# Trunk with gated LRU and SSD mixers, then stick-breaking attention

A Trainium2 kernel in Tile, and a series of changes to it. Each change is traced through the code, then its result is given.

The kernel runs a first layer with a gated linear recurrence and a state-space mixer over 17 row tiles, then a stick-breaking attention layer over 8 pairs of heads, then an output projection with a final norm. The operands of the projections are split into a high and a low part, and `mm3` sums three products per contraction block in PSUM. In the attention layer the generator `proj(p)` writes the k, v, q and gate blocks of a pair, while `attn(p)` writes its score, scan, transpose and value steps. `advance` moves the projection stream 1.75 calls per attention step, and the gates on `done` hold it back where a buffer is still to be read. Tile sets the semaphores and hands out the slots: in this layer five for `qt`, four for `sg`, one for the PSUM tag `acc`.

## The inputs

The reference program's inputs, by name, type and shape:

~~~text
x: float32 [1, 2048, 1024]
meta: float32 [16, 1024]
even_norm: float32 [1, 1024]
even_w_in: float32 [1, 1024, 4624]
lru_conv_w: float32 [1, 4, 1024]
lru_conv_b: float32 [1, 1024]
lru_w_a: float32 [1, 4, 256, 256]
lru_b_a: float32 [1, 1024]
lru_w_x: float32 [1, 4, 256, 256]
lru_b_x: float32 [1, 1024]
lru_lambda: float32 [1, 1024]
ssd_conv_w: float32 [1, 4, 1536]
ssd_conv_b: float32 [1, 1536]
ssd_dt_bias: float32 [1, 16]
ssd_a_log: float32 [1, 16]
ssd_d: float32 [1, 16]
ssd_norm: float32 [1, 1024]
even_w_out: float32 [1, 2048, 1024]
odd_norm: float32 [1, 1024]
odd_w_in: float32 [1, 1024, 4096]
odd_w_out: float32 [1, 1024, 1024]
final_norm: float32 [1024]
~~~

## The kernel

This version passes the check below. Parts that the changes do not touch are left out, as marked.

~~~python
from contextlib import ExitStack
import concourse.bass as bass
import concourse.tile as tile
from concourse import mybir
from concourse.masks import make_identity
from concourse._compat import with_exitstack
F32 = mybir.dt.float32
F32R = mybir.dt.float32r
F16 = mybir.dt.float16
I32 = mybir.dt.int32
AF = mybir.ActivationFunctionType
ALU = mybir.AluOpType
AX = mybir.AxisListType
PSUM = bass.MemoryType.PSUM
DRAM = bass.MemoryType.DRAM
P = 128
D = 1024
KT = 8
NM = 16
SEQ = 2048
L = NM + SEQ
EPS = 1e-6
HEADS = 16
EXP_MASK = 0x7F800000
TILES = [(0, NM)] + [(NM + P * i, P) for i in range(SEQ // P)]
NT = len(TILES)
CHUNKS = [(0, 412), (412, 412), (824, 412), (1236, 412), (1648, 416)]
CW = 416
@with_exitstack
def trunk_kernel(ctx: ExitStack, tc: tile.TileContext, a: dict, out: bass.AP, stop=None):
    nc = tc.nc
    V, S, G, T = nc.vector, nc.scalar, nc.gpsimd, nc.tensor
    def pool(name, bufs=1, side="left", space=None, stack=None):
        kw = dict(name=name, bufs=bufs, reuse_waits="tile")
        if space is not None:
            kw["space"] = space
        if side == "right":
            kw["side"] = "right"
        return (stack or ctx).enter_context(tc.tile_pool(**kw))
# ... lines 40 to 48 left out
    ya_d = dram.tile([2, P, KT, L], F16, name="ya_d")
    xbc_d = dram.tile([P, 12, L], F32, name="xbc_d")
    z_d = dram.tile([L, D], F32, name="z_d")
    ac_d = dram.tile([HEADS, NT, P], F32, name="ac_d")
    h1_d = dram.tile([L, D], F32, name="h1_d")
    o_d = dram.tile([P, KT, SEQ], F32, name="o_d")
    ident = const.tile([P, P], F32, name="ident")
    make_identity(nc, ident)
    ones = const.tile([P, P], F32, name="ones")
    V.memset(ones, 1.0)
    tri = const.tile([P, P], F32, name="tri")
    G.affine_select(out=tri, in_=ones, pattern=[[1, P]], compare_op=ALU.is_ge,
                    fill=0.0, base=0, channel_multiplier=-1)
    nhalf = const.tile([P, 1], F32, name="nhalf")
    V.memset(nhalf, -0.5)
    uh = slab.tile([P, KT, L], F16, name="uh")
    ul = slab.tile([P, KT, L], F16, name="ul")
    def rows(t):
        t0, n = TILES[t]
        return meta if t == 0 else x[0, t0 - NM:t0 - NM + n, :]
    def pow2_floor(dst, src):
        V.tensor_scalar(out=dst, in0=src, scalar1=1e-30, scalar2=None, op0=ALU.max)
        V.tensor_scalar(out=dst.bitcast(I32), in0=dst.bitcast(I32), scalar1=EXP_MASK,
                        scalar2=None, op0=ALU.bitwise_and)
    def rstd_of(ss, n, width, k=1.0):
        r = small.tile([P, 1], F32, name="rstd")
        V.tensor_scalar(out=r[:n], in0=ss[:n], scalar1=1.0 / (width * k * k),
                        scalar2=EPS / (k * k), op0=ALU.mult, op1=ALU.add)
        G.tensor_tensor(out=r[:n], in0=r[:n], in1=nhalf[:n], op=ALU.pow)
        return r
    def scaled_gain(p, src, name):
        row = p.tile([P, D], F32, name=name)
        nc.sync.dma_start(out=row, in_=src.rearrange("(o n) -> o n", o=1).to_broadcast([P, D]))
        m = small.tile([P, 1], F32, name="gm")
        V.tensor_reduce(out=m, in_=row, op=ALU.max, axis=AX.X, apply_absolute_value=True)
        p2 = small.tile([P, 1], F32, name="gp")
        pow2_floor(p2, m)
        r = small.tile([P, 1], F32, name="gr")
        V.reciprocal(out=r, in_=p2)
        V.tensor_scalar(out=row, in0=row, scalar1=r, scalar2=512.0, op0=ALU.mult, op1=ALU.mult)
        inv = const.tile([P, 1], F32, name=name + "_inv")
        V.tensor_scalar(out=inv, in0=p2, scalar1=1.0 / 512.0, scalar2=None, op0=ALU.mult)
        return row, inv
    def split_transposed(src, n, hi, lo, k0, c0, ps_pool, tag="tr"):
        tr = ps_pool.tile([P, 4, P], F32, name=tag, bufs=2)
        for k in range(4):
            T.transpose(tr[:, k, :n], src[:n, k * P:(k + 1) * P], ident[:n, :n])
        S.activation(out=hi[:, k0:k0 + 4, c0:c0 + n], in_=tr[:, :, :n], func=AF.Copy)
        V.tensor_tensor(out=lo[:, k0:k0 + 4, c0:c0 + n], in0=tr[:, :, :n],
                        in1=hi[:, k0:k0 + 4, c0:c0 + n], op=ALU.subtract)
    class WPrep:
        def __init__(self, wp, ps_pool, inv_u, width, groups):
            self.wp, self.ps, self.inv_u, self.width = wp, ps_pool, inv_u, width
            self.groups, self.raws, self.ready = groups, {}, {}
        def load(self, i):
            if i >= len(self.groups):
                return
            src = self.groups[i]
            n = src.shape[1]
            raw = self.wp.tile([P, KT, self.width], F32, name="wraw", bufs=2)
            nc.sync.dma_start(out=raw[:, :, :n], in_=src.rearrange("(k p) c -> p k c", p=P))
            self.raws[i] = raw, n
        def scale(self, i):
# ... lines 112 to 114 left out
            m = small.tile([P, 1], F32, name="wm")
            V.tensor_reduce(out=m, in_=raw[:, :, :n], op=ALU.max, axis=AX.XY, apply_absolute_value=True)
            ps = self.ps.tile([P, 1], F32, name="wps", tag="misc")
            T.matmul(ps, ones, m, start=True, stop=True)
            p2 = small.tile([P, 1], F32, name="wp2")
            pow2_floor(p2, ps)
            s = small.tile([P, 1], F32, name="ws")
            V.reciprocal(out=s, in_=p2)
            V.tensor_scalar(out=s, in0=s, scalar1=16384.0, scalar2=None, op0=ALU.mult)
            c = small.tile([P, 1], F32, name="wc", bufs=4)
# ... lines 125 to 127 left out
        def split(self, i):
            if i >= len(self.groups):
                return
            raw, n = self.raws.pop(i)
            s, c = self.ready[i]
            hi = self.wp.tile([P, KT, self.width], F16, name="whi", bufs=2)
            lo = self.wp.tile([P, KT, self.width], F16, name="wlo", bufs=2)
            S.activation(out=hi[:, :, :n], in_=raw[:, :, :n], func=AF.Copy, scale=s)
            V.scalar_tensor_tensor(out=lo[:, :, :n], in0=raw[:, :, :n], scalar=s, in1=hi[:, :, :n],
                                   op0=ALU.mult, op1=ALU.subtract)
            self.ready[i] = hi, lo, c
        def take(self, i):
            return self.ready.pop(i)
    def mm3(ps, lhs, rhs, nk, start=True, stop=True):
        lh, ll = lhs
        rh, rl = rhs
        for k in range(nk):
            T.matmul(ps, lh(k), rh(k), start=start and k == 0, stop=False)
            T.matmul(ps, lh(k), rl(k), start=False, stop=False)
            T.matmul(ps, ll(k), rh(k), start=False, stop=stop and k == nk - 1)
    def softplus(p, xin, dst, n, rows_=P):
        shape = list(xin.shape)
        t = [p.tile([P] + shape[1:], F32, name=f"sp{n}{i}") for i in range(3)]
# ... lines 151 to 163 left out
    prm = const.tile([P, KT, 9], F32, name="prm")
    scv = const.tile([P, 12, 5], F32, name="scv")
    nsp = const.tile([P, KT], F32, name="nsp")
    psp = const.tile([P, KT], F32, name="psp")
    ysc = const.tile([P, 2 * KT], F32, name="ysc")
    da = const.tile([P, NT, HEADS], F32, name="da")
    dtt = const.tile([P, NT, HEADS], F32, name="dtt")
    act = const.tile([P, NT, HEADS], F32, name="act")
    eac = const.tile([P, NT, HEADS], F32, name="eac")
    ela = const.tile([P, NT, HEADS], F32, name="ela")
    dst_ = const.tile([P, NT, HEADS], F32, name="dst_")
    dsk = const.tile([P, HEADS], F32, name="dsk")
    sA = ctx.enter_context(ExitStack())
    wp = pool("wp", stack=sA)
    with ExitStack() as s0:
# ... lines 179 to 182 left out
        for t in range(NT):
            t0, n = TILES[t]
            xt = p0.tile([P, D], F32, name="xt")
            nc.sync.dma_start(out=xt[:n], in_=rows(t))
            jk = p0.tile([P, D], F32, name="jk", bufs=2)
            ss = small.tile([P, 1], F32, name="ss")
# ... lines 189 to 194 left out
        pr = p01.tile([9, D], F32, name="pr")
# ... lines 196 to 199 left out
        pq = p01.tile([5, 1536], F32, name="pq")
        nc.sync.dma_start(out=pq[0:4], in_=a["ssd_conv_w"][0])
        nc.sync.dma_start(out=pq[4:5], in_=a["ssd_conv_b"])
        tp = q0.tile([P, KT, 9], F32, name="tp", tag="prm", bufs=1)
# ... lines 204 to 206 left out
        tq = q0.tile([P, 12, 5], F32, name="tq", tag="prm", bufs=1)
# ... lines 208 to 210 left out
        nl = p01.tile([P, KT], F32, name="nl")
# ... lines 212 to 217 left out
    def step(n=1):
        for _ in range(n):
            if bg:
                bg.pop(0)()
# ... lines 222 to 232 left out
    def feature_chunk(hi, lo, h, c0, n):
        ps = psA.tile([P, CW], F32, name="acc", bufs=5)
        mm3(ps[:, :n],
            (lambda k: hi[:, k, h * P:(h + 1) * P], lambda k: lo[:, k, h * P:(h + 1) * P]),
            (lambda k: uh[:, k, c0:c0 + n], lambda k: ul[:, k, c0:c0 + n]), KT)
        return ps
    def conv_block(p, ps, c0, n, cvec, wv, bv, wlast, xprev, dst, defer):
        xin = p.tile([P, 3 + CW], F32, name="xin", bufs=3)
# ... lines 241 to 259 left out
    dps = psA.tile([P, NT, HEADS], F32, name="dps", tag="misc")
# ... lines 261 to 265 left out
    with ExitStack() as sd:
        pd = pool("pd", side="right", stack=sd)
        db = pd.tile([P, HEADS], F32, name="db")
        al = pd.tile([P, HEADS], F32, name="al")
# ... lines 270 to 275 left out
        for r0, ts_ in ((NM, slice(0, 1)), (P, slice(1, NT))):
            nn = ts_.stop - ts_.start
            xx = pd.tile([P, nn, HEADS], F32, name="xx%d" % nn)[:r0]
# ... lines 279 to 285 left out
        cps = psA.tile([P, NT * HEADS], F32, name="cps", tag="misc")
        T.matmul(cps, tri, daf, start=True, stop=True)
        lps = psA.tile([P, NT * HEADS], F32, name="lps", tag="misc")
# ... lines 289 to 297 left out
        for q in range(0, NT, 4):
            m = min(4, NT - q)
            aps = psA.tile([HEADS, 4, P], F32, name="aps", tag="misc")
            for i in range(m):
                T.matmul(aps[:, i, :], da[:, q + i, :], tri, start=True, stop=True)
            asb = pd.tile([HEADS, 4, P], F32, name="asb")
# ... lines 304 to 306 left out
    with ExitStack() as sl:
        lr = pool("lr", bufs=1, side="right", stack=sl)
        for j in range(4):
            hi, lo, c = ready.pop(gi)
            lx = []
            for h in range(2):
                kt = 2 * j + h
                wl = small.tile([P, 1], F32, name="wl")
                V.tensor_scalar(out=wl, in0=prm[:, kt, 3:4], scalar1=c, scalar2=None, op0=ALU.mult)
                lxt = lr.tile([P, L], F32, name="lx", bufs=2)
# ... lines 317 to 331 left out
            for nm in ("lru_w_a", "lru_w_x"):
                graw = lr.tile([P, 2, 256], F32, name="graw", bufs=1)
                nc.sync.dma_start(out=graw, in_=a[nm][0, j].rearrange("(k p) c -> p k c", p=P))
                gh = lr.tile([P, 2, 256], F32R, name="gh", bufs=2)
                gl = lr.tile([P, 2, 256], F32R, name="gl", bufs=2)
# ... lines 337 to 339 left out
            R = [lr.tile([P, L], F32, name="R", bufs=2) for _ in range(2)]
            I = [lr.tile([P, L], F32, name="I", bufs=2) for _ in range(2)]
            H = [lr.tile([P, L], F32, name="H", bufs=2) for _ in range(2)]
            for ci, (c0, n) in enumerate(CHUNKS):
                xh = lr.tile([P, 2, CW], F32R, name="xh", bufs=2)
                xl = lr.tile([P, 2, CW], F32R, name="xl", bufs=2)
# ... lines 346 to 349 left out
                for h in range(2):
                    kt = 2 * j + h
                    for w, dst, bi in ((gw[0], R, 5), (gw[1], I, 6)):
                        ps = psA.tile([P, CW], F32, name="acc", bufs=5)
# ... lines 354 to 360 left out
            def chain(h, kt, R, I, H):
                q = lr.tile([P, L // 2], F32, name="q", bufs=1)
# ... lines 363 to 382 left out
            for h in range(2):
                kt = 2 * j + h
                for ci, (c0, n) in enumerate(CHUNKS):
                    ps = feature_chunk(hi, lo, h, c0, n)
                    sg = lr.tile([P, CW], F32, name="sg", bufs=2)
# ... lines 388 to 393 left out
                m = small.tile([P, 1], F32, name="ym")
                V.tensor_reduce(out=m, in_=H[h], op=ALU.max, axis=AX.X, apply_absolute_value=True)
                p2 = small.tile([P, 1], F32, name="yp")
                pow2_floor(p2, m)
                s = small.tile([P, 1], F32, name="ysx")
# ... lines 399 to 411 left out
    with ExitStack() as sx:
        xb = pool("xb", bufs=1, stack=sx)
        for j in range(6):
            hi, lo, c = ready.pop(gi)
            for h in range(2):
                b = 2 * j + h
                wl = small.tile([P, 1], F32, name="wl")
                V.tensor_scalar(out=wl, in0=scv[:, b, 3:4], scalar1=c, scalar2=None, op0=ALU.mult)
                cv = xb.tile([P, L], F32, name="cv", bufs=2)
# ... lines 421 to 431 left out
        woh = wo.tile([P, 16, D], F16, name="woh")
        wol = wo.tile([P, 16, D], F16, name="wol")
        wmx = small.tile([P, 16], F32, name="wmx")
        def wo_pass1(k):
            wr = xb.tile([P, D], F32, name="wr", bufs=3)
            nc.sync.dma_start(out=wr, in_=w_out0[k * P:(k + 1) * P, :])
            V.tensor_scalar(out=wr, in0=wr, scalar1=ysc[:, k:k + 1], scalar2=None, op0=ALU.mult)
            V.tensor_reduce(out=wmx[:, k:k + 1], in_=wr, op=ALU.max, axis=AX.X, apply_absolute_value=True)
        wst = const.tile([P, 16], F32, name="wst")
        woc = const.tile([P, 1], F32, name="woc")
        def wo_scale():
            m = small.tile([P, 1], F32, name="wm")
            V.tensor_reduce(out=m, in_=wmx, op=ALU.max, axis=AX.X)
            ps = psA.tile([P, 1], F32, name="wps", tag="misc")
            T.matmul(ps, ones, m, start=True, stop=True)
            p2 = small.tile([P, 1], F32, name="wp2")
            pow2_floor(p2, ps)
            s = small.tile([P, 1], F32, name="ws")
            V.reciprocal(out=s, in_=p2)
            V.tensor_scalar(out=wst, in0=ysc, scalar1=s, scalar2=16384.0, op0=ALU.mult, op1=ALU.mult)
            V.tensor_scalar(out=woc, in0=p2, scalar1=1.0 / 16384.0, scalar2=None, op0=ALU.mult)
        def wo_pass2(k):
            wr = xb.tile([P, D], F32, name="wr", bufs=3)
            nc.sync.dma_start(out=wr, in_=w_out0[k * P:(k + 1) * P, :])
            S.activation(out=woh[:, k, :], in_=wr, func=AF.Copy, scale=wst[:, k:k + 1])
            V.scalar_tensor_tensor(out=wol[:, k, :], in0=wr, scalar=wst[:, k:k + 1], in1=woh[:, k, :],
                                   op0=ALU.mult, op1=ALU.subtract)
        bg.extend([lambda k=k: wo_pass1(k) for k in range(16)])
        bg.append(wo_scale)
        bg.extend([lambda k=k: wo_pass2(k) for k in range(16)])
        for j in range(4):
            hi, lo, c = ready.pop(gi)
            for t in range(NT):
                t0, n = TILES[t]
                ps = psA.tile([P, CW], F32, name="acc", bufs=5)
                mm3(ps[:n, :256],
                    (lambda k: uh[:, k, t0:t0 + n], lambda k: ul[:, k, t0:t0 + n]),
                    (lambda k: hi[:, k, :], lambda k: lo[:, k, :]), KT)
                zt = xb.tile([P, 256], F32, name="zt", bufs=3)
                S.activation(out=zt[:n], in_=ps[:n, :256], func=AF.Silu, scale=c[:n])
                G.dma_start(out=z_d[t0:t0 + n, 256 * j:256 * j + 256], in_=zt[:n])
                if t == 8:
                    prep_scale(gi + 1)
                    prep_split(gi + 1)
                    prep_load(gi + 2)
                step(1)
            gi += 1
        while bg:
            step()
    sA.close()
    with ExitStack() as sb:
        pb = pool("pb", bufs=2, stack=sb)
        pb1 = pool("pb1", bufs=1, stack=sb)
        qb = pool("qb", bufs=1, space=PSUM, stack=sb)
        g1row, inv1 = scaled_gain(pb1, a["odd_norm"][0], "g1")
        stt = []
        for g in range(2):
            st = pb1.tile([P, 512], F32, name="st%d" % g)
            V.memset(st, 0.0)
            stt.append(st)
        jk = pb1.tile([P, D], F16, name="jkb")
        def bc(ap, n, m):
            return ap[:n].unsqueeze(2).to_broadcast([n, m, 64])
        def v3(ap):
            return ap.rearrange("p (h d) -> p h d", d=64)
        B = {}
        def loads_a(t):
            t0, n = TILES[t]
            b = B[t] = {}
            b["xs"] = pb.tile([P, 12, P], F32, name="xs", bufs=2)
            nc.sync.dma_start(out=b["xs"][:, :, :n], in_=xbc_d[:, :, t0:t0 + n])
            b["acr"] = []
            for g in range(2):
                acr = pb.tile([P, 8, P], F32, name="acr", bufs=3)
                nc.sync.dma_start(out=acr[:n, :, :n],
                                  in_=ac_d[8 * g:8 * g + 8, t, :n].unsqueeze(0).to_broadcast([n, 8, n]))
                b["acr"].append(acr)
        def load_z(t):
            t0, n = TILES[t]
            b = B[t]
            b["sz"] = pb.tile([P, D], F32, name="sz", bufs=1)
            nc.sync.dma_start(out=b["sz"][:n], in_=z_d[t0:t0 + n, :])
        def load_y(t):
            t0, n = TILES[t]
            b = B[t]
            b["ya"] = pb.tile([P, 2, KT, P], F16, name="ya", bufs=1)
            nc.sync.dma_start(out=b["ya"][:, 0, :, :n], in_=ya_d[0, :, :, t0:t0 + n])
            nc.sync.dma_start(out=b["ya"][:, 1, :, :n], in_=ya_d[1, :, :, t0:t0 + n])
        def load_h(t):
            t0, n = TILES[t]
            b = B[t]
            b["h"] = pb.tile([P, D], F32, name="h", bufs=1)
            nc.sync.dma_start(out=b["h"][:n], in_=rows(t))
        def s1(t):
# ... lines 526 to 528 left out
            gps = qb.tile([P, 2, P], F32, name="gps", tag="gb")
            for g in range(2):
                T.matmul(gps[:n, g, :n], xs[:, 8 + g, :n], xs[:, 10 + g, :n], start=True, stop=True)
            gm = pb1.tile([P, 2, P], F32, name="gmk")
            V.tensor_tensor(out=gm[:n, :, :n], in0=gps[:n, :, :n],
                            in1=tri[:n, :n].unsqueeze(1).to_broadcast([n, 2, n]), op=ALU.mult)
            bps = qb.tile([P, 2, P], F32, name="bps", tag="gb")
            for g in range(2):
                T.transpose(bps[:n, g, :], xs[:, 8 + g, :n], ident)
            bt = b["bt"] = pb1.tile([P, 2, P], F32, name="bt")
            S.activation(out=bt[:n], in_=bps[:n], func=AF.Copy)
            X = b["X"] = pb1.tile([P, D], F32, name="X")
            for k0 in (0, 4):
                xps = qb.tile([P, 512], F32, name="tr", bufs=2)
                for k in range(4):
                    T.transpose(xps[:n, k * P:(k + 1) * P], xs[:, k0 + k, :n], ident)
                S.activation(out=X[:n, k0 * P:k0 * P + 512], in_=xps[:n], func=AF.Copy)
            xd = b["xd"] = pb1.tile([P, D], F32, name="xd")
            xe = b["xe"] = pb1.tile([P, D], F32, name="xe")
# ... lines 548 to 550 left out
            for g in range(2):
                acr = b["acr"][g]
                for e in range(8):
                    hh = 8 * g + e
                    V.tensor_scalar(out=acr[:n, e, :n], in0=acr[:n, e, :n], scalar1=act[:n, t, hh:hh + 1],
                                    scalar2=0.0, op0=ALU.subtract, op1=ALU.min)
                S.activation(out=acr[:n, :, :n], in_=acr[:n, :, :n], func=AF.Exp)
                V.tensor_tensor(out=acr[:n, :, :n], in0=acr[:n, :, :n],
                                in1=gm[:n, g, :n].unsqueeze(1).to_broadcast([n, 8, n]), op=ALU.mult)
            b["y"] = pb1.tile([P, D], F32, name="y")
        def s2(t, g):
            t0, n = TILES[t]
            b = B[t]
            gs = slice(512 * g, 512 * g + 512)
            hs = slice(8 * g, 8 * g + 8)
            st = stt[g]
            yo = qb.tile([P, 512], F32, name="sac", bufs=3)
            T.matmul(yo[:n], b["xs"][:, 10 + g, :n], st, start=True, stop=True)
            yd = qb.tile([P, 512], F32, name="sac", bufs=3)
            for e in range(8):
                T.matmul(yd[:n, 64 * e:64 * e + 64], b["acr"][g][:n, e, :n],
                         b["xd"][:n, 512 * g + 64 * e:512 * g + 64 * e + 64], start=True, stop=True)
            dsp = qb.tile([P, 512], F32, name="sac", bufs=3)
            T.matmul(dsp, b["bt"][:n, g, :], b["xe"][:n, gs], start=True, stop=True)
            y = b["y"][:n, gs]
            G.tensor_tensor(out=v3(st), in0=v3(st), in1=bc(ela[:, t, hs], P, 8), op=ALU.mult)
            V.tensor_tensor(out=v3(y), in0=v3(yo[:n]), in1=bc(eac[:, t, hs], n, 8), op=ALU.mult)
            V.tensor_tensor(out=y, in0=y, in1=yd[:n], op=ALU.add)
            V.tensor_tensor(out=st, in0=st, in1=dsp, op=ALU.add)
            V.tensor_tensor(out=y, in0=y, in1=b["X"][:n, gs], op=ALU.add)
            V.tensor_tensor(out=y, in0=y, in1=b["sz"][:n, gs], op=ALU.mult)
            ss = small.tile([P, 1], F32, name="ssb")
            S.activation(out=jk[:n, gs], in_=y, func=AF.Square, accum_out=ss[:n])
            r = rstd_of(ss, n, 512, 1024.0)
            S.activation(out=y, in_=y, func=AF.Copy, scale=r[:n])
        def s3(t):
            t0, n = TILES[t]
            b = B[t]
            b["yb"] = pb1.tile([P, 2, KT, P], F16, name="yb")
            for k0 in (0, 4):
                split_transposed(b["y"][:, k0 * P:k0 * P + 512], n, b["yb"][:, 0], b["yb"][:, 1], k0, 0, qb)
        def o_part(t, part):
            t0, n = TILES[t]
            b = B[t]
            if part == 0:
                b["ops"] = [qb.tile([P, 512], F32, name="ops%d" % h) for h in range(2)]
            y = b["ya"] if part == 0 else b["yb"]
            for h in range(2):
                hs = slice(512 * h, 512 * h + 512)
                mm3(b["ops"][h][:n],
                    (lambda k: y[:, 0, k, :n], lambda k: y[:, 1, k, :n]),
                    (lambda k: woh[:, 8 * part + k, hs], lambda k: wol[:, 8 * part + k, hs]),
                    KT, start=part == 0, stop=part == 1)
        def o_done(t):
# ... lines 605 to 612 left out
            ss = small.tile([P, 1], F32, name="ssu")
# ... lines 614 to 617 left out
        def u_part(t):
            t0, n = TILES[t]
            for k0 in (0, 4):
                split_transposed(B[t]["h"][:, k0 * P:k0 * P + 512], n, uh, ul, k0, t0, qb)
            del B[t]
# ... lines 623 to 648 left out
    if stop == "B":
        for nm, t in (("ya", ya_d), ("xbc", xbc_d), ("z", z_d), ("h1", h1_d), ("ac", ac_d)):
            if "dbg_" + nm in a:
                nc.sync.dma_start(out=a["dbg_" + nm], in_=t)
        nc.sync.dma_start(out=a["dbg_uh"], in_=uh)
        nc.sync.dma_start(out=a["dbg_ul"], in_=ul)
        return
    with ExitStack() as sc:
        wp1 = pool("wp1", stack=sc)
        pc = pool("pc", stack=sc)
        qc = pool("qc", space=PSUM, stack=sc)
        onehot = pc.tile([P, 528], F32, name="onehot")
        V.memset(onehot[:, 0:400], 0.0)
        V.tensor_copy(out=onehot[:, 400:528], in_=ident)
        zero = pc.tile([P, 1], F32, name="zero")
        V.memset(zero, 0.0)
        class PSWrap:
            def tile(self, shape, dt, name=None, tag=None):
                return qc.tile(shape, dt, name=name, tag="acc")
        groups = []
        for p in range(8):
            for i in (1, 2, 0, 3):
                groups.append(w_in1[:, D * i + P * p:D * i + P * p + P])
        prep = WPrep(wp1, PSWrap(), inv1, P, groups)
        DN = 2.0 ** -16
        pairs = {}
        done = {-1: 4}
        def split_ps(ps, shape, hname, lname, bufs=2):
            h = pc.tile([P] + shape, F16, name=hname, bufs=bufs)
            l = pc.tile([P] + shape, F16, name=lname, bufs=bufs)
            S.activation(out=h, in_=ps, func=AF.Copy, scale=DN)
            V.scalar_tensor_tensor(out=l, in0=ps, scalar=DN, in1=h, op0=ALU.mult, op1=ALU.subtract)
            return h, l
        def proj(p):
            yield lambda: p < 2 or done[p - 2] == 4
            d = pairs[p] = {"q": {}, "g": {}}
            gi = 4 * p
            if p == 0:
                prep.load(0)
                prep.load(1)
                prep.scale(0)
                prep.split(0)
            def ahead(i, stage):
                if stage == 0:
                    prep.load(i + 1)
                elif stage == 1:
                    prep.scale(i)
                else:
                    prep.split(i)
            d["k"] = kk = pc.tile([P, 2, L], F16, name="kk", bufs=2)
            def fchunk(hi, lo, c0, n, res):
                ps = qc.tile([P, 512], F32, name="acc")
                res.append(ps)
                for k0 in range(0, KT, 2):
                    mm3(ps[:, :n], (lambda k: hi[:, k0 + k, :], lambda k: lo[:, k0 + k, :]),
                        (lambda k: uh[:, k0 + k, c0:c0 + n], lambda k: ul[:, k0 + k, c0:c0 + n]), 2,
                        start=k0 == 0, stop=k0 == KT - 2)
                    yield
            hi, lo, ck = prep.take(gi)
            for ci, (c0, n) in enumerate(CHUNKS):
                res = []
                yield from fchunk(hi, lo, c0, n, res)
                h, l = split_ps(res[0][:, :n], [n], "sth", "stl")
                nc.sync.dma_start(out=kk[0:64, 0, c0:c0 + n], in_=h[0:64])
                nc.sync.dma_start(out=kk[64:P, 0, c0:c0 + n], in_=l[0:64])
                nc.sync.dma_start(out=kk[0:64, 1, c0:c0 + n], in_=l[64:P])
                nc.sync.dma_start(out=kk[64:P, 1, c0:c0 + n], in_=h[64:P])
                if ci < 3:
                    ahead(gi + 1, ci)
                yield
            hi, lo, cv = prep.take(gi + 1)
            d["v"] = vv = pc.tile([P, 2, NT, P], F16, name="vv", bufs=2)
            co = pc.tile([P, 1], F32, name="co", bufs=2)
            V.tensor_scalar(out=co, in0=cv, scalar1=2.0, scalar2=None, op0=ALU.mult)
            d["co"] = co
            for gix, tg in enumerate(([0], [1, 2, 3, 4], [5, 6, 7, 8], [9, 10, 11, 12], [13, 14, 15, 16])):
                ps = qc.tile([P, 4, P], F32, name="acc")
                for ti, t in enumerate(tg):
                    t0, n = TILES[t]
                    mm3(ps[:n, ti, :],
                        (lambda k: uh[:, k, t0:t0 + n], lambda k: ul[:, k, t0:t0 + n]),
                        (lambda k: hi[:, k, :], lambda k: lo[:, k, :]), KT)
                    yield
                vh, vl = vv[:n, 0, tg[0]:tg[-1] + 1, :], vv[:n, 1, tg[0]:tg[-1] + 1, :]
                S.activation(out=vh, in_=ps[:n, :len(tg), :], func=AF.Copy, scale=DN)
                V.scalar_tensor_tensor(out=vl, in0=ps[:n, :len(tg), :], scalar=DN, in1=vh,
                                       op0=ALU.mult, op1=ALU.subtract)
                if gix < 3:
                    ahead(gi + 2, gix)
                yield
            hi, lo, cq = prep.take(gi + 2)
            cz = pc.tile([P, 1], F32, name="cz", bufs=2)
            V.tensor_scalar(out=cz, in0=ck, scalar1=cq, scalar2=2.0 ** 29, op0=ALU.mult, op1=ALU.mult)
            ncz = pc.tile([P, 1], F32, name="ncz", bufs=2)
            V.tensor_scalar(out=ncz, in0=cz, scalar1=-1.0, scalar2=None, op0=ALU.mult)
            d["cz"], d["ncz"] = cz, ncz
            for ci in range(4):
                c0 = NM + 512 * ci
                yield lambda: done[p - 1] >= ci
                res = []
                yield from fchunk(hi, lo, c0, 512, res)
                h = pc.tile([P, 512], F16, name="sth", bufs=2)
                qt = pc.tile([P, 3, 512], F16, name="qt", bufs=5)
                S.activation(out=h, in_=res[0], func=AF.Copy, scale=DN)
                V.scalar_tensor_tensor(out=qt[:, 2, :], in0=res[0], scalar=DN, in1=h,
                                       op0=ALU.mult, op1=ALU.subtract)
                for hd in range(2):
                    for s0 in (0, 64):
                        nc.sync.dma_start(out=qt[s0:s0 + 64, hd, :], in_=h[64 * hd:64 * hd + 64])
                d["q"][ci] = qt
                if ci < 3:
                    ahead(gi + 3, ci)
                yield
            d["ready"] = True
            hi, lo, cg = prep.take(gi + 3)
            for ci in range(4):
                c0 = NM + 512 * ci
                yield lambda: done[p - 1] >= ci + 1
                res = []
                yield from fchunk(hi, lo, c0, 512, res)
                sg = pc.tile([P, 512], F32, name="sg", bufs=4)
                S.activation(out=sg, in_=res[0], func=AF.Sigmoid, scale=cg)
                V.scalar_tensor_tensor(out=sg, in0=res[0], scalar=cg, in1=sg, op0=ALU.mult, op1=ALU.mult)
                d["g"][ci] = sg
                if ci < 3:
                    ahead(gi + 4, ci)
                yield
        def attn(p):
            d = pairs[p]
            units = []
            for i in range(4):
                top = NM + 512 * (i + 1)
                for k0 in [NM + 512 * m for m in range(i, 0, -1)] + [0]:
                    units.append((i, k0, (512 if k0 else 528), k0 + (512 if k0 else 528) == top))
            carry = {}
            def zstep(u, hd, j, store):
                i, k0, w, diag = u
                wd = w - 512 + P * (j + 1) if diag else w
                zp = qc.tile([P, 1024], F32, name="zp", bufs=2)
                kk, qt = d["k"], d["q"][i]
                for c0 in range(0, wd, 512):
                    n = min(512, wd - c0)
                    ks = slice(k0 + c0, k0 + c0 + n)
                    T.matmul(zp[:, c0:c0 + n], qt[:, hd, P * j:P * j + P], kk[:, hd, ks],
                             start=True, stop=False)
                    hp = slice(64 * hd, 64 * hd + 64)
                    T.matmul(zp[:, c0:c0 + n], qt[hp, 2, P * j:P * j + P], kk[hp, hd, ks],
                             start=False, stop=True)
                wt = pc.tile([P, 528], F32, name="wt", bufs=16)
                e = pc.tile([P, 529], F32, name="e", bufs=4)
                S.activation(out=e[:, :wd], in_=zp[:, :wd], func=AF.Sigmoid, scale=d["ncz"])
                S.activation(out=wt[:, :wd], in_=zp[:, :wd], func=AF.Sigmoid, scale=d["cz"])
                if diag:
                    G.memset(e[:, wd:wd + 1], 0.0)
                    V.tensor_tensor_scan(out=e[:, :wd][:, ::-1], data0=e[:, :wd][:, ::-1],
                                         data1=onehot[:, 528 - wd:][:, ::-1], initial=0.0,
                                         op0=ALU.mult, op1=ALU.max)
                else:
                    cr = carry[hd, j]
                    G.tensor_copy(out=e[:, wd:wd + 1], in_=cr)
                    V.tensor_tensor_scan(out=e[:, :wd][:, ::-1], data0=e[:, :wd][:, ::-1],
                                         data1=zero.to_broadcast([P, wd]), initial=cr,
                                         op0=ALU.mult, op1=ALU.max)
                if k0:
                    cr = pc.tile([P, 1], F32, name="carry", bufs=20)
# ... lines 814 to 817 left out
            def zsteps(u, store):
                for hd in range(2):
                    for j in range(4):
                        zstep(u, hd, j, store)
                        yield
            def tstep(u, sub, store):
# ... lines 824 to 826 left out
                for hd in range(2):
                    tp = qc.tile([P, 512], F32, name="tp", bufs=2)
                    for j in range(jmin, 4):
                        T.transpose(tp[:kn, P * j:P * j + P], store[hd, j][:, off:off + kn], ident)
                    hi = pc.tile([P, 512], F16, name="hi", bufs=4)
                    lo = pc.tile([P, 512], F16, name="lo", bufs=4)
                    js = slice(P * jmin, 512)
                    S.activation(out=hi[:kn, js], in_=tp[:kn, js], func=AF.Copy, scale=32768.0)
                    V.scalar_tensor_tensor(out=lo[:kn, js], in0=tp[:kn, js], scalar=32768.0, in1=hi[:kn, js],
                                           op0=ALU.mult, op1=ALU.subtract)
                    r.append((hi, lo))
                return r
            def pstep(op, sub, r, first, last):
                off, kn, vt, jmin = sub
                js = slice(P * jmin, 512)
                vv = d["v"]
                for q, (vi, wi) in enumerate(((0, 0), (1, 0), (0, 1))):
                    for hd in range(2):
                        T.matmul(op[64 * hd:64 * hd + 64, js], vv[:kn, vi, vt, 64 * hd:64 * hd + 64],
                                 r[hd][wi][:kn, js], start=first and q == 0, stop=last and q == 2)
            def subs_of(u):
                i, k0, w, diag = u
                r = []
                for m in range(4):
                    o = (NM if k0 == 0 else 0) + P * m
                    r.append((o, P, (k0 + o - NM) // P + 1, m if diag else 0))
                if k0 == 0:
                    r.append((0, NM, 0, 0))
                return r
            store = {}
            for _ in zsteps(units[0], store):
                yield
            pend = None
            for ui, u in enumerate(units):
                i, k0, w, diag = u
                if diag:
                    op = qc.tile([P, 512], F32, name="op", bufs=1)
                nstore = {}
                zs = zsteps(units[ui + 1], nstore) if ui + 1 < len(units) else iter(())
                subs = subs_of(u)
                for si, sub in enumerate(subs):
                    r = tstep(u, sub, store)
                    next(zs, None)
                    if pend is not None:
                        pend()
                    next(zs, None)
                    first, last = diag and si == 0, k0 == 0 and si == len(subs) - 1
                    def pend(op=op, sub=sub, r=r, first=first, last=last, i=i):
                        pstep(op, sub, r, first, last)
                        if last:
                            og = pc.tile([P, 512], F32, name="og", bufs=2)
                            V.scalar_tensor_tensor(out=og, in0=op, scalar=d["co"], in1=d["g"][i],
                                                   op0=ALU.mult, op1=ALU.mult)
                            nc.sync.dma_start(out=o_d[:, p, 512 * i:512 * i + 512], in_=og)
                            done[p] += 1
                    if k0 == 0 and si == len(subs) - 1:
                        pend()
                        pend = None
                    yield
                for _ in zs:
                    pass
                store = nstore
        def all_proj():
            for p in range(8):
                yield from proj(p)
        stream = all_proj()
        gate = [None]
        def advance():
            if gate[0] is not None:
                if not gate[0]():
                    return False
                gate[0] = None
            gate[0] = next(stream, None)
            return True
        acc = 0.0
        for p in range(8):
            done[p] = 0
            while not pairs.get(p, {}).get("ready"):
                assert advance()
            for _ in attn(p):
                acc += 1.75
                while acc >= 1.0:
                    acc -= 1.0
                    advance()
    if stop == "C":
        nc.sync.dma_start(out=a["dbg_o"], in_=o_d)
        return
    with ExitStack() as se:
        pe = pool("pe", bufs=2, stack=se)
        pe1 = pool("pe1", bufs=1, stack=se)
        qe = pool("qe", bufs=2, space=PSUM, stack=se)
        fg = pe1.tile([P, D], F32, name="fg")
        nc.sync.dma_start(out=fg, in_=a["final_norm"].rearrange("(o n) -> o n", o=1).to_broadcast([P, D]))
        w1h = pe1.tile([P, KT, D], F32R, name="w1h")
        w1l = pe1.tile([P, KT, D], F32R, name="w1l")
        for k in range(KT):
            wr = pe.tile([P, D], F32, name="wr")
            nc.sync.dma_start(out=wr, in_=w_out1[k * P:(k + 1) * P, :])
            S.activation(out=w1h[:, k, :], in_=wr, func=AF.Copy)
            V.tensor_tensor(out=w1l[:, k, :], in0=wr, in1=w1h[:, k, :].bitcast(F32), op=ALU.subtract)
        def d_load(t):
            ot = pe.tile([P, KT, P], F32, name="ot")
            nc.sync.dma_start(out=ot, in_=o_d[:, :, P * t:P * t + P])
            h1 = pe.tile([P, D], F32, name="hd")
            nc.sync.dma_start(out=h1, in_=h1_d[NM + P * t:NM + P * t + P, :])
            oh = pe.tile([P, KT, P], F32R, name="oh")
            ol = pe.tile([P, KT, P], F32R, name="ol")
            S.activation(out=oh, in_=ot, func=AF.Copy)
            V.tensor_tensor(out=ol, in0=ot, in1=oh.bitcast(F32), op=ALU.subtract)
            return h1, oh, ol
        nxt = d_load(0)
        for t in range(SEQ // P):
            h1, oh, ol = nxt
            pss = []
            for h in range(2):
                hs = slice(512 * h, 512 * h + 512)
                ps = qe.tile([P, 512], F32, name="po%d" % h)
                mm3(ps, (lambda k: oh[:, k, :], lambda k: ol[:, k, :]),
                    (lambda k: w1h[:, k, hs], lambda k: w1l[:, k, hs]), KT)
                pss.append(ps)
            if t + 1 < SEQ // P:
# ... lines 948 to 951 left out
            jk = pe.tile([P, D], F16, name="jke")
            ss = small.tile([P, 1], F32, name="sse")
# ... lines 954 to 957 left out
_INS = ['x', 'meta', 'even_norm', 'even_w_in', 'lru_conv_w', 'lru_conv_b', 'lru_w_a', 'lru_b_a',
# ... lines 959 to 961 left out
_OUTS = [((1, 2048, 1024), 'float32')]
def kernel(**inputs):
# ... lines 964 to 970 left out
    for name in _INS:
        v = _np.ascontiguousarray(inputs[name])
        arrays[f"in_{name}_dram"] = v
        args[name] = nc.dram_tensor(f"in_{name}_dram", v.shape, _mybir.dt.from_np(v.dtype), kind="ExternalInput").ap()
    shape, dtype = _OUTS[0]
    res = nc.dram_tensor("out_0_dram", shape, _mybir.dt.from_np(_np.dtype(dtype)), kind="ExternalOutput").ap()
# ... lines 977 to 981 left out
~~~

## The check

Each version is built for the chip and then run in the instruction-level simulator with its race detector on. The run must end, and the outputs must be finite and agree with the reference within bounds. A version can fail by a data race (a PSUM bank conflict among them), a semaphore race, a deadlock, NaN or inf, wrong values, a read of memory that it has not written, or a refusal by the build. The simulator fills memory that was never written with NaN and refuses most reads of bytes that still belong to an earlier tile. Tile gives a tile its slot at its first write; tiles of one tag take their slots in the order in which the code first writes them, while other ready work may be reordered; a deadlock over slots is found when the kernel is built.

## Change 1, to the kernel above

This one passes the check and is taken as given; some later changes start from it.

~~~diff
--- before.py
+++ after.py
@@ -29,6 +29,7 @@
 @with_exitstack
 def trunk_kernel(ctx: ExitStack, tc: tile.TileContext, a: dict, out: bass.AP, stop=None):
     nc = tc.nc
+    ctx.enter_context(tc.manual_schedule())
     V, S, G, T = nc.vector, nc.scalar, nc.gpsimd, nc.tensor
     def pool(name, bufs=1, side="left", space=None, stack=None):
         kw = dict(name=name, bufs=bufs, reuse_waits="tile")
@@ -763,7 +764,6 @@
             hi, lo, cg = prep.take(gi + 3)
             for ci in range(4):
                 c0 = NM + 512 * ci
-                yield lambda: done[p - 1] >= ci + 1
                 res = []
                 yield from fchunk(hi, lo, c0, 512, res)
                 sg = pc.tile([P, 512], F32, name="sg", bufs=4)
~~~

## Change 2, to the kernel above

~~~diff
--- before.py
+++ after.py
@@ -501,10 +501,10 @@
             b["xs"] = pb.tile([P, 12, P], F32, name="xs", bufs=2)
             nc.sync.dma_start(out=b["xs"][:, :, :n], in_=xbc_d[:, :, t0:t0 + n])
             b["acr"] = []
-            for g in range(2):
-                acr = pb.tile([P, 8, P], F32, name="acr", bufs=3)
+            for g in range(4):
+                acr = pb.tile([P, 4, P], F32, name="acr", bufs=5)
                 nc.sync.dma_start(out=acr[:n, :, :n],
-                                  in_=ac_d[8 * g:8 * g + 8, t, :n].unsqueeze(0).to_broadcast([n, 8, n]))
+                                  in_=ac_d[4 * g:4 * g + 4, t, :n].unsqueeze(0).to_broadcast([n, 4, n]))
                 b["acr"].append(acr)
         def load_z(t):
             t0, n = TILES[t]
@@ -548,15 +548,15 @@
             G.tensor_tensor(out=v3(xd[:n]), in0=v3(X[:n]), in1=bc(dtt[:, t, :], n, HEADS), op=ALU.mult)
             G.tensor_tensor(out=v3(xe[:n]), in0=v3(X[:n]), in1=bc(dst_[:, t, :], n, HEADS), op=ALU.mult)
             G.tensor_tensor(out=v3(X[:n]), in0=v3(X[:n]), in1=bc(dsk, n, HEADS), op=ALU.mult)
-            for g in range(2):
+            for g in range(4):
                 acr = b["acr"][g]
-                for e in range(8):
-                    hh = 8 * g + e
+                for e in range(4):
+                    hh = 4 * g + e
                     V.tensor_scalar(out=acr[:n, e, :n], in0=acr[:n, e, :n], scalar1=act[:n, t, hh:hh + 1],
                                     scalar2=0.0, op0=ALU.subtract, op1=ALU.min)
                 S.activation(out=acr[:n, :, :n], in_=acr[:n, :, :n], func=AF.Exp)
                 V.tensor_tensor(out=acr[:n, :, :n], in0=acr[:n, :, :n],
-                                in1=gm[:n, g, :n].unsqueeze(1).to_broadcast([n, 8, n]), op=ALU.mult)
+                                in1=gm[:n, g // 2, :n].unsqueeze(1).to_broadcast([n, 4, n]), op=ALU.mult)
             b["y"] = pb1.tile([P, D], F32, name="y")
         def s2(t, g):
             t0, n = TILES[t]
@@ -568,7 +568,7 @@
             T.matmul(yo[:n], b["xs"][:, 10 + g, :n], st, start=True, stop=True)
             yd = qb.tile([P, 512], F32, name="sac", bufs=3)
             for e in range(8):
-                T.matmul(yd[:n, 64 * e:64 * e + 64], b["acr"][g][:n, e, :n],
+                T.matmul(yd[:n, 64 * e:64 * e + 64], b["acr"][2 * g + e // 4][:n, e % 4, :n],
                          b["xd"][:n, 512 * g + 64 * e:512 * g + 64 * e + 64], start=True, stop=True)
             dsp = qb.tile([P, 512], F32, name="sac", bufs=3)
             T.matmul(dsp, b["bt"][:n, g, :], b["xe"][:n, gs], start=True, stop=True)
~~~

The change splits each tile's two eight-head `acr` buffers into four four-head buffers, with `bufs` going from 3 to 5, and adapts the indexing in `s1` and `s2`. Two things are to be checked: whether `acr` and `gm` indices still pair every head with its own data and group, and whether `loads_a` for the next tile can wait for `acr` slots without holding up loads that `s2` needs.

Tile `g` of four loads `ac_d[4 * g:4 * g + 4, t, :n]`, and `s1` subtracts column `hh = 4 * g + e` of `act` from its row `e`, so both name head 4g + e. `g // 2` is 0 for tiles 0 and 1 and 1 for tiles 2 and 3, which is the group of heads 0 to 7 and 8 to 15. `s2` reads head 8g + e from tile `2 * g + e // 4`, row `e % 4`, the quotient and remainder by four. All sixteen heads keep their data.

Five slots of 2048 bytes take 10240 bytes per partition, where three of 4096 took 12288. The next `loads_a` finds one free slot; its other three tiles wait for tiles 0, 1 and 2 of the current row tile, which the `yd` matmuls release. Those read `acr` and `xd`, both fed by the current `loads_a`, and need a `sac` slot. `sac` slots come back through the VectorE reads of `yo`, `yd` and `dsp`, which stand ahead of the `b["sz"]` product. The wait ends without the current row tile's `load_z`, so `s2` does not circle back to it.

Verdict: it passes the check.

Result: the version passed the check.

## Change 3, to the kernel above

~~~diff
--- before.py
+++ after.py
@@ -29,6 +29,7 @@
 @with_exitstack
 def trunk_kernel(ctx: ExitStack, tc: tile.TileContext, a: dict, out: bass.AP, stop=None):
     nc = tc.nc
+    ctx.enter_context(tc.manual_schedule())
     V, S, G, T = nc.vector, nc.scalar, nc.gpsimd, nc.tensor
     def pool(name, bufs=1, side="left", space=None, stack=None):
         kw = dict(name=name, bufs=bufs, reuse_waits="tile")
@@ -878,7 +879,6 @@
                             V.scalar_tensor_tensor(out=og, in0=op, scalar=d["co"], in1=d["g"][i],
                                                    op0=ALU.mult, op1=ALU.mult)
                             nc.sync.dma_start(out=o_d[:, p, 512 * i:512 * i + 512], in_=og)
-                            done[p] += 1
                     if k0 == 0 and si == len(subs) - 1:
                         pend()
                         pend = None
@@ -886,28 +886,17 @@
                 for _ in zs:
                     pass
                 store = nstore
-        def all_proj():
-            for p in range(8):
-                yield from proj(p)
-        stream = all_proj()
-        gate = [None]
-        def advance():
-            if gate[0] is not None:
-                if not gate[0]():
-                    return False
-                gate[0] = None
-            gate[0] = next(stream, None)
-            return True
-        acc = 0.0
+        for _ in proj(0):
+            pass
         for p in range(8):
-            done[p] = 0
-            while not pairs.get(p, {}).get("ready"):
-                assert advance()
+            pr_ = proj(p + 1) if p < 7 else iter(())
+            k = 0
             for _ in attn(p):
-                acc += 1.75
-                while acc >= 1.0:
-                    acc -= 1.0
-                    advance()
+                next(pr_, None)
+                next(pr_, None)
+            for _ in pr_:
+                pass
+            del pairs[p]
     if stop == "C":
         nc.sync.dma_start(out=a["dbg_o"], in_=o_d)
         return
~~~

The change enters `tc.manual_schedule()` and replaces the `done`-gated `advance` driver with two unconditional steps of `proj(p + 1)` per step of `attn(p)`, draining the rest afterwards. Two things are to be checked: whether each `qt` slot's last score matmul in `attn(p)` is written before `proj(p + 1)` reuses it, and whether each `sg` slot's `og` read is written before `proj(p + 1)` reuses it.

The old gate yields remain as plain stops, so `proj(p + 1)` has 1 + 25 + 22 + 24 + 24 = 96, and its call n falls on step n/2, rounded up, of `attn(p)`. For pair 1 the `qt` tiles are written by calls 54, 60, 66 and 72, at steps 27, 30, 33 and 36. The first takes the fifth slot; the others take those of pair 0's chunks 0, 1 and 2, whose last `zstep` is written by steps 8, 17 and 30. This place holds.

The `sg` tiles come at steps 39, 42, 45 and 48, while pair 0's `og` products are written at steps 13, 22, 35 and 52. Chunk 3 therefore asks for a slot when pair 0's chunk 3 and three tiles of pair 1 hold all four.

`S.activation(out=sg` waits for that `og`. The manual schedule keeps ScalarE's instructions in the order in which the code writes them, so the `hi` copies of steps 49 to 52 stand behind it. Step 49 fills both `tp` slots and step 50's transpose waits. The last `pstep` calls lack `hi`, `op` never completes, and the `og` that would free the slot never runs.

Verdict: it deadlocks.

Result: the version deadlocked.

~~~text
DeadlockException: Deadlock detected!
Tile sg_16925 (needed by I-16926, InstActivation from kernel.py::771) is waiting for a slot of tag 'sg' (without tag= or offset=, a tile's tag is its name) of pool 'pc' (bufs=4); all of that tag's slots are held by sg_14146, sg_16415, sg_16589, sg_16773.
Tile tp_16952 (needed by I-16953, InstMatmult from kernel.py::831) is waiting for a slot of tag 'tp' (without tag= or offset=, a tile's tag is its name) of pool 'qc' (bufs=2); all of that tag's slots are held by tp_16928, tp_16937.
If the tiles on a line above must be live at the same time, raise bufs= for their tag or give some of them another tag.
  line 966, in kernel: with _tile.TileContext(nc) as tc:
~~~

## Change 4, on top of change 1

~~~diff
--- before.py
+++ after.py
@@ -764,6 +764,7 @@
             hi, lo, cg = prep.take(gi + 3)
             for ci in range(4):
                 c0 = NM + 512 * ci
+                yield lambda: done[p - 1] >= ci + 1
                 res = []
                 yield from fchunk(hi, lo, c0, 512, res)
                 sg = pc.tile([P, 512], F32, name="sg", bufs=4)
~~~

The change puts back the `done[p - 1] >= ci + 1` gate ahead of each `sg` chunk in `proj`, with the manual schedule kept. Two things are to be checked: whether every `d["g"][i]` is set before `pend` reads it for the `og` product, and whether each gate is satisfied by the time the `assert advance()` loop needs the stream to move.

With the gate back, `proj(p)` has 96 stops, and `d["ready"] = True` runs in the call that ends at stop 73, the gate yield of chunk 0. Chunk `ci` of `sg` is set by the call that ends at stop 78 + 6`ci`: the 5th, 11th, 17th and 23rd `advance` of `attn(p)`. The `og` products stand at steps 13, 22, 35 and 52, with 21 calls made before step 13 and 36 before step 22. Every `d["g"][i]` is set before `pend` reads it.

The `sg` gates ask for at most `done[p - 1]` = 4, which the ended `attn(p - 1)` gives, or the entry `{-1: 4}` for pair 0. Of the 91 calls in `attn(p)`, 23 end `proj(p)` and 68 bring `proj(p + 1)` to stop 68. Its first gate asks for `done[p - 1] == 4` or a pair below 2, which holds. Its q gates, yielded by calls 72, 78, 84 and 90, ask for 0 to 3; call 72 is in step 42, and `done[p]` is 3 from step 35.

No call is refused. The `assert advance()` loop then passes plain stops 69 to 72 and leaves at 73, where `ready` is set.

Verdict: it passes the check.

Result: the version passed the check.

## Change 5, on top of change 1

~~~diff
--- before.py
+++ after.py
@@ -668,7 +668,7 @@
                 return qc.tile(shape, dt, name=name, tag="acc")
         groups = []
         for p in range(8):
-            for i in (1, 2, 0, 3):
+            for i in (1, 0, 2, 3):
                 groups.append(w_in1[:, D * i + P * p:D * i + P * p + P])
         prep = WPrep(wp1, PSWrap(), inv1, P, groups)
         DN = 2.0 ** -16
@@ -681,7 +681,6 @@
             V.scalar_tensor_tensor(out=l, in0=ps, scalar=DN, in1=h, op0=ALU.mult, op1=ALU.subtract)
             return h, l
         def proj(p):
-            yield lambda: p < 2 or done[p - 2] == 4
             d = pairs[p] = {"q": {}, "g": {}}
             gi = 4 * p
             if p == 0:
@@ -717,7 +716,29 @@
                 if ci < 3:
                     ahead(gi + 1, ci)
                 yield
-            hi, lo, cv = prep.take(gi + 1)
+            hi, lo, cq = prep.take(gi + 1)
+            cz = pc.tile([P, 1], F32, name="cz", bufs=2)
+            V.tensor_scalar(out=cz, in0=ck, scalar1=cq, scalar2=2.0 ** 29, op0=ALU.mult, op1=ALU.mult)
+            ncz = pc.tile([P, 1], F32, name="ncz", bufs=2)
+            V.tensor_scalar(out=ncz, in0=cz, scalar1=-1.0, scalar2=None, op0=ALU.mult)
+            d["cz"], d["ncz"] = cz, ncz
+            for ci in range(4):
+                c0 = NM + 512 * ci
+                res = []
+                yield from fchunk(hi, lo, c0, 512, res)
+                h = pc.tile([P, 512], F16, name="sth", bufs=2)
+                qt = pc.tile([P, 3, 512], F16, name="qt", bufs=5)
+                S.activation(out=h, in_=res[0], func=AF.Copy, scale=DN)
+                V.scalar_tensor_tensor(out=qt[:, 2, :], in0=res[0], scalar=DN, in1=h,
+                                       op0=ALU.mult, op1=ALU.subtract)
+                for hd in range(2):
+                    for s0 in (0, 64):
+                        nc.sync.dma_start(out=qt[s0:s0 + 64, hd, :], in_=h[64 * hd:64 * hd + 64])
+                d["q"][ci] = qt
+                if ci < 3:
+                    ahead(gi + 2, ci)
+                yield
+            hi, lo, cv = prep.take(gi + 2)
             d["v"] = vv = pc.tile([P, 2, NT, P], F16, name="vv", bufs=2)
             co = pc.tile([P, 1], F32, name="co", bufs=2)
             V.tensor_scalar(out=co, in0=cv, scalar1=2.0, scalar2=None, op0=ALU.mult)
@@ -735,32 +756,8 @@
                 V.scalar_tensor_tensor(out=vl, in0=ps[:n, :len(tg), :], scalar=DN, in1=vh,
                                        op0=ALU.mult, op1=ALU.subtract)
                 if gix < 3:
-                    ahead(gi + 2, gix)
+                    ahead(gi + 3, gix)
                 yield
-            hi, lo, cq = prep.take(gi + 2)
-            cz = pc.tile([P, 1], F32, name="cz", bufs=2)
-            V.tensor_scalar(out=cz, in0=ck, scalar1=cq, scalar2=2.0 ** 29, op0=ALU.mult, op1=ALU.mult)
-            ncz = pc.tile([P, 1], F32, name="ncz", bufs=2)
-            V.tensor_scalar(out=ncz, in0=cz, scalar1=-1.0, scalar2=None, op0=ALU.mult)
-            d["cz"], d["ncz"] = cz, ncz
-            for ci in range(4):
-                c0 = NM + 512 * ci
-                yield lambda: done[p - 1] >= ci
-                res = []
-                yield from fchunk(hi, lo, c0, 512, res)
-                h = pc.tile([P, 512], F16, name="sth", bufs=2)
-                qt = pc.tile([P, 3, 512], F16, name="qt", bufs=5)
-                S.activation(out=h, in_=res[0], func=AF.Copy, scale=DN)
-                V.scalar_tensor_tensor(out=qt[:, 2, :], in0=res[0], scalar=DN, in1=h,
-                                       op0=ALU.mult, op1=ALU.subtract)
-                for hd in range(2):
-                    for s0 in (0, 64):
-                        nc.sync.dma_start(out=qt[s0:s0 + 64, hd, :], in_=h[64 * hd:64 * hd + 64])
-                d["q"][ci] = qt
-                if ci < 3:
-                    ahead(gi + 3, ci)
-                yield
-            d["ready"] = True
             hi, lo, cg = prep.take(gi + 3)
             for ci in range(4):
                 c0 = NM + 512 * ci
@@ -878,7 +875,6 @@
                             V.scalar_tensor_tensor(out=og, in0=op, scalar=d["co"], in1=d["g"][i],
                                                    op0=ALU.mult, op1=ALU.mult)
                             nc.sync.dma_start(out=o_d[:, p, 512 * i:512 * i + 512], in_=og)
-                            done[p] += 1
                     if k0 == 0 and si == len(subs) - 1:
                         pend()
                         pend = None
@@ -886,28 +882,17 @@
                 for _ in zs:
                     pass
                 store = nstore
-        def all_proj():
-            for p in range(8):
-                yield from proj(p)
-        stream = all_proj()
-        gate = [None]
-        def advance():
-            if gate[0] is not None:
-                if not gate[0]():
-                    return False
-                gate[0] = None
-            gate[0] = next(stream, None)
-            return True
-        acc = 0.0
+        for _ in proj(0):
+            pass
         for p in range(8):
-            done[p] = 0
-            while not pairs.get(p, {}).get("ready"):
-                assert advance()
+            pr_ = proj(p + 1) if p < 7 else iter(())
+            k = 0
             for _ in attn(p):
-                acc += 1.75
-                while acc >= 1.0:
-                    acc -= 1.0
-                    advance()
+                next(pr_, None)
+                next(pr_, None)
+            for _ in pr_:
+                pass
+            del pairs[p]
     if stop == "C":
         nc.sync.dma_start(out=a["dbg_o"], in_=o_d)
         return
~~~

The change reorders `groups` and `proj` to k, q, v, gate, drops the `done` gates, and drives `proj(p + 1)` two steps per step of `attn(p)`. Two things are to be checked: whether each `sg` slot's `og` read is written before `proj(p + 1)` reuses it, and whether each of the five `qt` slots has its last `zstep` reader written before `proj(p + 1)` reuses it.

`proj(p + 1)` now has 25 + 20 + 22 + 20 = 87 stops, two per step of `attn(p)`. Pair 1's `sg` chunk 3 is written by call 87, at step 44, while pair 0's last `og` stands at step 52. That is a fault, but a later one: the q block comes long before it.

The `qt` tiles are written by calls 30, 35, 40 and 45, at steps 15, 18, 20 and 23. With five slots, chunk 3 takes that of pair 0's chunk 2. The units of chunk 2 have their `zstep` calls written up to step 30, so at step 23 fourteen are still to come. The other slots hold pair 0's chunk 3 and pair 1's chunks 0 to 2.

The DMAs into `qt` wait for that slot, and so does the VectorE write to `qt[:, 2, :]`. It is also the last read of the single `acc` tile. Call 46, still in step 23, writes the first v matmul, which needs `acc` and waits on TensorE. The manual schedule of change 1 keeps TensorE's instructions in the order in which the code writes them, so the fourteen `zstep` calls stand behind that matmul. They alone release the `qt` slot, and the circle is closed.

Verdict: it deadlocks.

Result: the version deadlocked.

~~~text
DeadlockException: Deadlock detected!
Tile acc_15225 (needed by I-15226, InstMatmult from kernel.py::146) is waiting for a slot of tag 'acc' (without tag= or offset=, a tile's tag is its name) of pool 'qc' (bufs=1); all of that tag's slots are held by acc_15113.
Tile qt_15215 (needed by I-15218, InstDMACopy from kernel.py::736) is waiting for a slot of tag 'qt' (without tag= or offset=, a tile's tag is its name) of pool 'pc' (bufs=5); all of that tag's slots are held by qt_13531, qt_13568, qt_14744, qt_14913, qt_15054.
If the tiles on a line above must be live at the same time, raise bufs= for their tag or give some of them another tag.
  line 962, in kernel: with _tile.TileContext(nc) as tc:
~~~

## Change 6, on top of change 1

~~~diff
--- before.py
+++ after.py
@@ -673,7 +673,6 @@
         prep = WPrep(wp1, PSWrap(), inv1, P, groups)
         DN = 2.0 ** -16
         pairs = {}
-        done = {-1: 4}
         def split_ps(ps, shape, hname, lname, bufs=2):
             h = pc.tile([P] + shape, F16, name=hname, bufs=bufs)
             l = pc.tile([P] + shape, F16, name=lname, bufs=bufs)
@@ -681,7 +680,6 @@
             V.scalar_tensor_tensor(out=l, in0=ps, scalar=DN, in1=h, op0=ALU.mult, op1=ALU.subtract)
             return h, l
         def proj(p):
-            yield lambda: p < 2 or done[p - 2] == 4
             d = pairs[p] = {"q": {}, "g": {}}
             gi = 4 * p
             if p == 0:
@@ -717,7 +715,29 @@
                 if ci < 3:
                     ahead(gi + 1, ci)
                 yield
-            hi, lo, cv = prep.take(gi + 1)
+            hi, lo, cq = prep.take(gi + 1)
+            cz = pc.tile([P, 1], F32, name="cz", bufs=2)
+            V.tensor_scalar(out=cz, in0=ck, scalar1=cq, scalar2=2.0 ** 29, op0=ALU.mult, op1=ALU.mult)
+            ncz = pc.tile([P, 1], F32, name="ncz", bufs=2)
+            V.tensor_scalar(out=ncz, in0=cz, scalar1=-1.0, scalar2=None, op0=ALU.mult)
+            d["cz"], d["ncz"] = cz, ncz
+            for ci in range(4):
+                c0 = NM + 512 * ci
+                res = []
+                yield from fchunk(hi, lo, c0, 512, res)
+                h = pc.tile([P, 512], F16, name="sth", bufs=2)
+                qt = pc.tile([P, 3, 512], F16, name="qt", bufs=5)
+                S.activation(out=h, in_=res[0], func=AF.Copy, scale=DN)
+                V.scalar_tensor_tensor(out=qt[:, 2, :], in0=res[0], scalar=DN, in1=h,
+                                       op0=ALU.mult, op1=ALU.subtract)
+                for hd in range(2):
+                    for s0 in (0, 64):
+                        nc.sync.dma_start(out=qt[s0:s0 + 64, hd, :], in_=h[64 * hd:64 * hd + 64])
+                d["q"][ci] = qt
+                if ci < 3:
+                    ahead(gi + 2, ci)
+                yield
+            hi, lo, cv = prep.take(gi + 2)
             d["v"] = vv = pc.tile([P, 2, NT, P], F16, name="vv", bufs=2)
             co = pc.tile([P, 1], F32, name="co", bufs=2)
             V.tensor_scalar(out=co, in0=cv, scalar1=2.0, scalar2=None, op0=ALU.mult)
@@ -735,32 +755,8 @@
                 V.scalar_tensor_tensor(out=vl, in0=ps[:n, :len(tg), :], scalar=DN, in1=vh,
                                        op0=ALU.mult, op1=ALU.subtract)
                 if gix < 3:
-                    ahead(gi + 2, gix)
+                    ahead(gi + 3, gix)
                 yield
-            hi, lo, cq = prep.take(gi + 2)
-            cz = pc.tile([P, 1], F32, name="cz", bufs=2)
-            V.tensor_scalar(out=cz, in0=ck, scalar1=cq, scalar2=2.0 ** 29, op0=ALU.mult, op1=ALU.mult)
-            ncz = pc.tile([P, 1], F32, name="ncz", bufs=2)
-            V.tensor_scalar(out=ncz, in0=cz, scalar1=-1.0, scalar2=None, op0=ALU.mult)
-            d["cz"], d["ncz"] = cz, ncz
-            for ci in range(4):
-                c0 = NM + 512 * ci
-                yield lambda: done[p - 1] >= ci
-                res = []
-                yield from fchunk(hi, lo, c0, 512, res)
-                h = pc.tile([P, 512], F16, name="sth", bufs=2)
-                qt = pc.tile([P, 3, 512], F16, name="qt", bufs=5)
-                S.activation(out=h, in_=res[0], func=AF.Copy, scale=DN)
-                V.scalar_tensor_tensor(out=qt[:, 2, :], in0=res[0], scalar=DN, in1=h,
-                                       op0=ALU.mult, op1=ALU.subtract)
-                for hd in range(2):
-                    for s0 in (0, 64):
-                        nc.sync.dma_start(out=qt[s0:s0 + 64, hd, :], in_=h[64 * hd:64 * hd + 64])
-                d["q"][ci] = qt
-                if ci < 3:
-                    ahead(gi + 3, ci)
-                yield
-            d["ready"] = True
             hi, lo, cg = prep.take(gi + 3)
             for ci in range(4):
                 c0 = NM + 512 * ci
@@ -878,7 +874,6 @@
                             V.scalar_tensor_tensor(out=og, in0=op, scalar=d["co"], in1=d["g"][i],
                                                    op0=ALU.mult, op1=ALU.mult)
                             nc.sync.dma_start(out=o_d[:, p, 512 * i:512 * i + 512], in_=og)
-                            done[p] += 1
                     if k0 == 0 and si == len(subs) - 1:
                         pend()
                         pend = None
@@ -886,28 +881,17 @@
                 for _ in zs:
                     pass
                 store = nstore
-        def all_proj():
-            for p in range(8):
-                yield from proj(p)
-        stream = all_proj()
-        gate = [None]
-        def advance():
-            if gate[0] is not None:
-                if not gate[0]():
-                    return False
-                gate[0] = None
-            gate[0] = next(stream, None)
-            return True
-        acc = 0.0
+        for _ in proj(0):
+            pass
         for p in range(8):
-            done[p] = 0
-            while not pairs.get(p, {}).get("ready"):
-                assert advance()
+            pr_ = proj(p + 1) if p < 7 else iter(())
+            k = 0
             for _ in attn(p):
-                acc += 1.75
-                while acc >= 1.0:
-                    acc -= 1.0
-                    advance()
+                next(pr_, None)
+                next(pr_, None)
+            for _ in pr_:
+                pass
+            del pairs[p]
     if stop == "C":
         nc.sync.dma_start(out=a["dbg_o"], in_=o_d)
         return
~~~

The change moves the q section of `proj` ahead of the v section, removes `done` and its gates, and drives `proj(p + 1)` two steps per step of `attn(p)`. Two things are to be checked: whether each `qt` slot's last `zstep` reader is written before `proj(p + 1)` reuses it, and whether the block order in `groups` matches the roles given to `prep.take(gi + 1)` and `prep.take(gi + 2)`.

Without gate yields, the k block of `proj(p + 1)` takes stops 1 to 25 and the q block stops 26 to 45, two stops per step of `attn(p)`. Pair 1's fourth `qt` is written by call 45, at step 23. The five slots then hold pair 0's chunks 2 and 3 and pair 1's chunks 0, 1 and 2, and the oldest is pair 0's chunk 2. Its `zstep` readers are written up to step 30.

`V.scalar_tensor_tensor(out=qt[:, 2, :]` waits for this slot, as do the DMAs into `qt`. That instruction also reads the only `acc` tile. Call 46 puts the v block's first `mm3` matmul on TensorE, where it waits for `acc`. The remaining `zstep` matmuls follow it on that in-order queue, so the `qt` slot is never returned.

`groups` still lists blocks `(1, 2, 0, 3)`, yet `prep.take(gi + 1)` now serves q and `prep.take(gi + 2)` serves v. The two weights are exchanged, a second fault in the values. Pair 1's `sg` chunk 3, at step 44, also precedes pair 0's `og` at step 52. The `qt` circle at step 23 comes first and stops the build before any value exists.

Verdict: it deadlocks.

Result: the version deadlocked.

~~~text
DeadlockException: Deadlock detected!
Tile acc_15225 (needed by I-15226, InstMatmult from kernel.py::146) is waiting for a slot of tag 'acc' (without tag= or offset=, a tile's tag is its name) of pool 'qc' (bufs=1); all of that tag's slots are held by acc_15113.
Tile qt_15215 (needed by I-15218, InstDMACopy from kernel.py::735) is waiting for a slot of tag 'qt' (without tag= or offset=, a tile's tag is its name) of pool 'pc' (bufs=5); all of that tag's slots are held by qt_13531, qt_13568, qt_14744, qt_14913, qt_15054.
If the tiles on a line above must be live at the same time, raise bufs= for their tag or give some of them another tag.
  line 961, in kernel: with _tile.TileContext(nc) as tc:
~~~
